# A change to a kernel

A Trainium2 kernel in Tile. Each change is traced through the code before it is run; then its result is given, and at the end why.

## The inputs

From the reference program:

~~~python
D_MODEL = 1024
BATCH = 1
SEQ = 256
DEPTH = 2
RWKV_HEADS = 8
RWKV_HEAD_DIM = 64
RWKV_WIDTH = RWKV_HEADS * RWKV_HEAD_DIM
DECAY_LORA = 64
ICLR_LORA = 64
GATE_LORA = 128
RWKV_GN_EPS = 64e-5
RWKV_COLS = 3 * RWKV_WIDTH + DECAY_LORA + ICLR_LORA + GATE_LORA
RWKV_SPLITS = (RWKV_WIDTH, 2 * RWKV_WIDTH, 3 * RWKV_WIDTH, 3 * RWKV_WIDTH + DECAY_LORA, 3 * RWKV_WIDTH + DECAY_LORA + ICLR_LORA)
NSA_Q_HEADS = 8
NSA_KV_HEADS = 2
NSA_GROUP = NSA_Q_HEADS // NSA_KV_HEADS
NSA_HEAD_DIM = 64
NSA_WIDTH = NSA_Q_HEADS * NSA_HEAD_DIM
CMP_STRIDE = 16
CMP_BLOCK = 2 * CMP_STRIDE
CMP_HIDDEN = 256
SEL_BLOCK = 64
SEL_TOPK = 16
WINDOW = 512
Q_BLOCK = 128
FORCE_SCORE = 1e4
NEG_INF = -1e30
ROPE_THETA = 500000.0
ROPE_DIM = NSA_HEAD_DIM // 4
KV_COLS = 6 * NSA_KV_HEADS * NSA_HEAD_DIM
NSA_GATE_COLS = 3 * NSA_Q_HEADS
MERGE_COLS = 2 * D_MODEL
IN_COLS = RWKV_COLS + NSA_WIDTH + KV_COLS + NSA_GATE_COLS + MERGE_COLS
N_EXPERTS = 16
N_GROUPS = 4
TOP_K = 2
D_EXPERT = 512
~~~

The reference program's inputs, by name, type and shape:

~~~text
x: float32 [1, 256, 1024]
c: float32 [1, 1024]
w_ada: float32 [2, 1024, 6144]
b_ada: float32 [2, 6144]
norm_g: float32 [2, 2, 1024]
w_in: float32 [2, 1024, 5144]
b_in: float32 [2, 5144]
rwkv_mu: float32 [2, 1792]
rwkv_w0: float32 [2, 512]
rwkv_w2: float32 [2, 64, 512]
rwkv_a0: float32 [2, 512]
rwkv_a2: float32 [2, 64, 512]
rwkv_g2: float32 [2, 128, 512]
rwkv_k_k: float32 [2, 512]
rwkv_k_a: float32 [2, 512]
rwkv_r_k: float32 [2, 8, 64]
rwkv_gn_g: float32 [2, 512]
rwkv_gn_b: float32 [2, 512]
qk_norm_g: float32 [2, 4, 64]
cmp_pos: float32 [2, 2, 32, 64]
cmp_w1: float32 [2, 2, 2048, 256]
cmp_w2: float32 [2, 2, 256, 64]
w_up_rwkv: float32 [2, 512, 1024]
w_up_nsa: float32 [2, 512, 1024]
w_out: float32 [2, 1024, 1024]
router_w: float32 [1024, 16]
router_b: float32 [16]
exp_w_gate: float32 [2, 16, 1024, 512]
exp_w_up: float32 [2, 16, 1024, 512]
exp_w_down: float32 [2, 16, 512, 1024]
~~~

## The kernel

This version passes the check below. Parts that the changes do not touch are left out, as marked.

~~~python
import itertools
import math
from contextlib import ExitStack, contextmanager
import numpy as np
import concourse.bass as bass
import concourse.tile as tile
from concourse import mybir
from concourse._compat import with_exitstack
F32 = mybir.dt.float32
F32R = mybir.dt.float32r
I32 = mybir.dt.int32
AF = mybir.ActivationFunctionType
ALU = mybir.AluOpType
AX = mybir.AxisListType
T = 256
D = 1024
L = 2
NK = D // 128
NE = 16
FIRST = (4, 5, 12, 13)
CAPS = (32,) * 5 + (64,) * 6 + (96,)
UNITS = (((0, 32), (1, 32), (2, 32), (3, 32)), ((11, 96), (4, 32)), ((5, 64), (6, 64)), ((7, 64), (8, 64)), ((9, 64), (10, 64)))
LATER = 0
PW = (1, 2, 4, 12)
STEPS = "x0 p0 x1 p1 a i0 a i1 k c0 a b x2 p2 h0 i2 a c1 x3 h1 p3 i3 a q0 z c2 c3 q1 m4 r"
K = dict(mlo=0, olo=0, at='a', pt='a', ss='v', ch=0, kp='v', bon='p', al='v', ysq='p', ya='p', yc='v', tha='p', ar='p', m='v', rsq='a', rope='p', ps=(2, 2, 2, 1, 1), mab=(0, 0, 0))
MS, MP, MQ = K["mab"]
XB = 4
SQV = 0
DUM = 0
RA_N, RB_N, RC_N, RE_N = 3, 5, 8, 2
NEG = -1e30
TINY = float(np.finfo(np.float32).tiny)
DEC = 0.5 * math.exp(-0.5)
GELU_C = math.sqrt(2.0 / math.pi)
MAGIC = float(0x5F3759DF)
V_ADA, V_NG, V_BIN, V_MU, V_W0, V_A0, V_KK, V_KA, V_RK, V_GNG, V_GNB, V_BM, V_C = (
    0, 48, 64, 78, 92, 96, 100, 104, 108, 112, 116, 120, 136)
NV = 144
C_ID, C_TRI, C_IO, C_LOW, C_KEY = 0, 128, 256, 512, 528
NC = 544
C_B64, C_SM, C_AM, C_CM, C_B8, C_LM, C_BM, C_DJ, C_RM, C_COS, C_SIN, C_CC, C_CS, C_RI, C_ST = (
    0, 128, 384, 640, 768, 896, 1088, 1096, 1104, 1360, 1376, 1392, 1400, 1408, 1410)
NR_ = 1442
R_B, R_G = 0, 1304
NR = 1304 + 256
M_WA, M_G2, M_C2, M_CP, M_WG = 0, 512, 1024, 1280, 1312
NM = 1312 + 192
def _rope(pos):
    inv = np.power(np.float32(500000.0), -np.arange(8, dtype=np.float32) * np.float32(2.0) / np.float32(16))
    ang = pos.astype(np.float32)[:, None] * inv[None, :].astype(np.float32)
    return np.cos(ang).astype(np.float32), np.sin(ang).astype(np.float32)
def _constants():
# ... lines 54 to 85 left out
    c[:32, C_CC:C_CC + 8] = np.tile(co, (2, 1))
    c[:32, C_CS:C_CS + 8] = np.tile(si, (2, 1))
# ... lines 88 to 92 left out
def tile_trunk(ctx: ExitStack, tc: tile.TileContext, a: dict, layers=L, dump=None):
    nc = tc.nc
    ve, ac, po, pe, sp = nc.vector, nc.scalar, nc.gpsimd, nc.tensor, nc.sync
    dump = dump or (lambda *x: None)
    cst = ctx.enter_context(tc.tile_pool(name="cst", bufs=1))
    ringa = ctx.enter_context(tc.tile_pool(name="ringa", bufs=RA_N, reuse_waits="tile"))
    lay = ctx.enter_context(tc.tile_pool(name="lay", bufs=1))
    tn = ctx.enter_context(tc.tile_pool(name="tn", bufs=2))
    phase = {}
    def psum_phase(name, **bufs):
        if phase:
            phase["stack"].close()
        phase["stack"] = ExitStack()
        phase["pool"] = phase["stack"].enter_context(
            tc.tile_pool(name="ps" + name, bufs=2, space=bass.MemoryType.PSUM, reuse_waits="tile"))
        phase["bufs"] = bufs
    def ps(tag):
        return phase["pool"].tile([128, 512], F32, name="ps_" + tag, tag=tag, bufs=phase["bufs"][tag])
    C = cst.tile([128, NC], F32, name="C")
    ac.dma_start(C[:, 0:128], a["cst"][:, 0:128])
    ident = C[:, C_ID:C_ID + 128]
    ones = cst.tile([128, 128], F32, name="ones")
    ve.memset(ones, 1.0)
    part32 = cst.tile([128, 1], F32, name="part32")
    ve.memset(part32, 1.0 / 32)
    mhalf = cst.tile([128, 1], F32, name="mhalf")
    ve.memset(mhalf, -0.5)
    xT = cst.tile([128, NK, T], F32, name="xT")
    rw = cst.tile([128, NK * NE + NE], F32, name="rw")
    @contextmanager
    def later(n):
        tc.cur_priority += n
        yield
        tc.cur_priority -= n
    def load(name, *idx, pool=None):
        w = (pool or ringa).tile([128, 2048], F32, name="w", tag="w")
        src = a[name]
        for i in idx:
            src = src[i]
        sp.dma_start(w, src)
        return w
    def rsqrt_n(x, n, pool, parts=128):
        it = pool.tile([128, n], I32, name="rs_i", tag=f"rs_i{n}", bufs=2)[:parts]
        h = pool.tile([128, n], F32, name="rs_h", tag=f"rs_h{n}", bufs=2)[:parts]
        t = pool.tile([128, n], F32, name="rs_t", tag=f"rs_t{n}", bufs=2)[:parts]
# ... lines 138 to 141 left out
        for i in range(3):
            ve.tensor_mul(t, y, y)
            ve.tensor_mul(t, t, h)
            y2 = pool.tile([128, n], F32, name="rs_y", tag=f"rs_y{n}_{i % 2}", bufs=2)[:parts]
# ... lines 146 to 148 left out
    def rsqrt(x, n, pool, parts=128):
        if n not in PW:
            return rsqrt_n(x, n, pool, parts)
        y = pool.tile([128, n], F32, name="rs", tag=f"rs{n}")[:parts]
        persist["pow"] = po.tensor_tensor(y, x, mhalf[:parts].to_broadcast([parts, n]), op=ALU.pow)
        return y
    ENG = {"p": po, "v": ve, "a": ac}
    def cp(e, out, x):
        if e == "a":
            ac.activation(out, x, AF.Copy)
        else:
            ENG[e].tensor_copy(out, x)
    def sqr(e, out, x):
        if e == "a":
            ac.activation(out, x, AF.Square)
        else:
            ENG[e].tensor_mul(out, x, x)
    def bc(ap, shape):
        return ap.to_broadcast(shape)
    def load_vec(l, e=ac):
        v = lay.tile([128, NV], F32, name="vec", tag="vec", bufs=2)
        e.dma_start(v, a["vec"][l])
        return v
    def ada_begin(v):
        cs = lay.tile([128, NK], F32, name="cs", tag="cs")
        ac.activation(cs, v[:, V_C:V_C + 8], AF.Tanh, scale=0.5)
        ve.tensor_scalar(cs, cs, 0.5, 0.5, op0=ALU.mult, op1=ALU.add)
        ve.tensor_mul(cs, cs, v[:, V_C:V_C + 8])
        return cs
    def ada_piece(l, ci, mod, v, crow, pool):
        for j in range(4):
            w = pool.tile([128, D], F32, name="wa", tag="wa")
            sp.dma_start(w, a["ada"][l, ci, j // 2, :, (j % 2) * D:(j % 2) * D + D])
            o = 4 * ci + j
            ve.tensor_tensor_reduce(w, w, crow, 1.0, 0.0, op0=ALU.mult, op1=ALU.add, accum_out=mod[:, o:o + 1])
        ve.tensor_add(mod[:, ci * 4:ci * 4 + 4], mod[:, ci * 4:ci * 4 + 4], v[:, V_ADA + ci * 4:V_ADA + ci * 4 + 4])
    def sumsq(p, d, sq):
        ac.activation(sq, xT[:, d, :], AF.Square)
        j = 32 * (d % 4)
        pe.matmul(p[j:j + 32, 0:T], lhsT=ones[:, 0:32], rhs=sq, start=(d < 4), stop=(d >= 4), skip_group_check=True)
    def sumsq_end(p, r):
        ac.activation(r, p[:, 0:T], AF.Copy)
        p = ps("tr")
        for tt in range(2):
            pe.matmul(p[:, tt:tt + 1], lhsT=r[:, tt * 128:tt * 128 + 128], rhs=part32, start=True, stop=True)
        return p
    def norm_rs(p):
        ms = tn.tile([128, 2], F32, name="ms", tag="ms")
        ve.tensor_scalar(ms, p[:, 0:2], 1.0 / D, 1e-6, op0=ALU.mult, op1=ALU.add)
        return rsqrt(ms, 2, tn)
    def norm_gain(v, which, mod, sc0):
        G = tn.tile([128, NK], F32, name="ng", tag="ng")
        for i in (0, 4):
            o = V_NG + 8 * which + i
            ve.scalar_tensor_tensor(G[:, i:i + 4], mod[:, sc0 + i:sc0 + i + 4], 1.0, v[:, o:o + 4], op0=ALU.add, op1=ALU.mult)
        return G
    def rs_rows(rs):
        pr = ps("tr")
        for tt in range(2):
            pe.matmul(pr[:, tt * 128:tt * 128 + 128], lhsT=rs[:, tt:tt + 1].to_broadcast([128, 128]), rhs=ident,
                      start=True, stop=True)
        return pr
    def norm_apply(h2, pr, G, mod, sh0, room):
        for k in range(NK):
            t = room[k // 4][:, k % 4]
            sh = mod[:, sh0 + k:sh0 + k + 1]
            ve.scalar_tensor_tensor(t, xT[:, k, :], G[:, k:k + 1], pr[:, 0:T], op0=ALU.mult, op1=ALU.mult)
            ac.activation(h2[0][:, k, :], t, AF.Identity, bias=sh)
            ve.scalar_tensor_tensor(h2[1][:, k, :], t, sh, h2[0][:, k, :].bitcast(F32), op0=ALU.add, op1=ALU.subtract)
    def split(hi, lo, x, e=ve):
        ac.activation(hi, x, AF.Copy)
        e.tensor_sub(lo, x, hi.bitcast(F32))
    def split_w(pool, w, e=ve):
        wh, wl = [pool.tile([128, NK, 128], F32R, name=f"w2{i}", tag=f"w2{i}") for i in range(2)]
        split(wh, wl, w, e)
        return wh, wl
    def mm3(out, w2, x2, ks=range(NK)):
        for j in range(2):
            for k in ks:
                for i in range(2 - j):
                    pe.matmul(out, lhsT=w2[i][:, k, :], rhs=x2[j][:, k, :], start=(k == ks[0] and not (i or j)),
                              stop=(k == ks[-1] and j == 1), skip_group_check=True)
    persist = {}
    psum_phase("A0", **dict(zip(("mm", "tr", "rw", "sq", "rc"), K["ps"])))
    v = load_vec(0, sp)
    sp.dma_start(xT, a["x"])
    cs = ada_begin(v)
    mod = lay.tile([128, 48], F32, name="mod", tag="mod", bufs=2)
    with tc.tile_pool(name="start", bufs=8, reuse_waits="tile") as start:
        csx = start.tile([128, NK, 32], F32, name="csx", tag="csx", bufs=1)
        ve.tensor_copy(csx, bc(cs.unsqueeze(2), [128, NK, 32]))
        x2 = start.tile([128, NK, T], F32, name="x2", tag="x2", bufs=1)
        ac.activation(x2, xT, AF.Square)
        sq = start.tile([128, T], F32, name="sq", tag="sq", bufs=1)
        ve.tensor_reduce(sq, x2.rearrange("p k t -> p t k"), axis=AX.X, op=ALU.add)
        pss = ps("sq")
        for tt in range(2):
            pe.matmul(pss[:, tt:tt + 1], lhsT=sq[:, tt * 128:tt * 128 + 128], rhs=ones[:, 0:1], start=True, stop=True)
        persist["pr"] = rs_rows(norm_rs(pss))
        for ci in (2, 0, 3, 1):
            p = ps("mm")
            for r in range(2):
                w = load("ada0", ci, r, pool=start)
                for j in range(4):
                    pe.matmul(p[32 * j:32 * j + 32, :], lhsT=csx[:, 4 * r + j], rhs=w[:, 512 * j:512 * j + 512],
                              start=(r == 0), stop=(r == 1), skip_group_check=True)
            rows_ = start.tile([128, 512], F32, name="adar", tag="adar", bufs=2)
            ac.activation(rows_, p, AF.Copy)
            p = ps("rw")
            for j in range(4):
                pe.matmul(p[:, j:j + 1], lhsT=rows_[:, 128 * j:128 * j + 128], rhs=part32, start=True, stop=True)
            ve.tensor_add(mod[:, ci * 4:ci * 4 + 4], p[:, 0:4], v[:, V_ADA + ci * 4:V_ADA + ci * 4 + 4])
    persist["mod"], persist["vec"] = mod, v
    ve.tensor_copy(C[0:1, 128:129], mod[0:1, 0:1])
    sp.dma_start(C[:, 128:], a["cst"][:, 128:NC])
    for l in range(layers):
        mod, v = persist["mod"], persist["vec"]
        persist["pow0"] = persist["pow"]
        todo = [(l, ci, mod, v) for ci in range(4, 12)]
        if l + 1 < layers:
            mod2, v2 = lay.tile([128, 48], F32, name="mod", tag="mod", bufs=2), load_vec(l + 1)
            persist["mod"], persist["vec"] = mod2, v2
            todo += [(l + 1, ci, mod2, v2) for ci in range(4)]
        def pair(name, pool):
            return [pool.tile([128, NK, T], F32R, name=f"{name}{i}", tag=f"{name}{i}") for i in range(2)]
        h2 = pair("h2", lay)
        P = ExitStack()
        adp = P.enter_context(tc.tile_pool(name=f"adp{l}", bufs=2, reuse_waits="tile"))
        wk = P.enter_context(tc.tile_pool(name=f"wk{l}", bufs=1, reuse_waits="tile"))
        wsp = P.enter_context(tc.tile_pool(name=f"wsp{l}", bufs=2, reuse_waits="tile"))
        def parts(k, n):
            return [wsp.tile([128, 1024], F32R, name=f"w2{i}", tag=f"w2{i}")[:, 0:k * n].rearrange("p (k n) -> p k n", k=k)
                    for i in range(2)]
        R = lay.tile([128, NR_], F32, name="R", tag="R")
# ... lines 283 to 285 left out
        row = wk.tile([128, NR], F32, name="row")
        mis = wk.tile([128, NM], F32, name="mis")
# ... lines 288 to 292 left out
        hv = wk.tile([128, 8], F32, name="hv")
        ve.tensor_scalar(hv, v[:, V_W0:V_W0 + 8], 0.5, None, op0=ALU.mult)
        hka = wk.tile([128, 8], F32, name="hka")
        ve.tensor_scalar(hka[:, 0:4], v[:, V_KA:V_KA + 4], 0.5, None, op0=ALU.mult)
        ve.tensor_scalar(hka[:, 4:8], v[:, V_KA:V_KA + 4], -0.5, 1.0, op0=ALU.mult, op1=ALU.add)
        omu = wk.tile([128, 28], F32, name="omu")
        ve.tensor_scalar(omu[:, 0:14], v[:, V_MU:V_MU + 14], -1.0, 1.0, op0=ALU.mult, op1=ALU.add)
        ve.tensor_mul(omu[:, 14:28], omu[:, 0:14], v[:, V_BIN:V_BIN + 14])
        hbm = wk.tile([128, 16], F32, name="hbm")
        ve.tensor_scalar(hbm, v[:, V_BM:V_BM + 16], 0.5, None, op0=ALU.mult)
        yaT = wk.tile([128, 4, T], F32, name="yaT")
        win = persist.pop("win", {})
        def wcol(ci, l=l, win=win):
            if ci not in win:
                win[ci] = load("win", l, ci).rearrange("p (k n) -> p k n", k=4 if 8 <= ci < 12 else NK)
            return win[ci]
        NA = ExitStack()
        nka = NA.enter_context(tc.tile_pool(name=f"nka{l}", bufs=1, reuse_waits="tile", side="right"))
        RP = ExitStack()
        rk3 = RP.enter_context(tc.tile_pool(name=f"ri{l}", bufs=1, reuse_waits="tile", side="right"))
        rk2 = RP.enter_context(tc.tile_pool(name=f"rk{l}", bufs=1, reuse_waits="tile", side="right"))
        RQ = ExitStack()
        rk1 = RQ.enter_context(tc.tile_pool(name=f"rp{l}", bufs=1, reuse_waits="tile"))
        def rt(shape, name, bufs=1, dt=F32):
            return (rk3 if name in ("Xs", "TT", "Tm", "Al") else rk2).tile([128] + shape, dt, name=name, tag=name, bufs=bufs)
        def rp(shape, name, bufs=1, dt=F32):
            return rk1.tile([128] + shape, dt, name=name, tag=name, bufs=bufs)
# ... lines 320 to 338 left out
        crow = lay.tile([128, D], F32, name="crow", tag="crow")
# ... lines 340 to 346 left out
        TL = rp([T], "TL")
# ... lines 348 to 366 left out
        def channels(p):
            cols = [((2 + 3 * p + i) // 2, 128 * ((2 + 3 * p + i) % 2)) for i in range(3)]
            xr, xk, xv = rp([T], "xr", XB), rp([T], "xk", XB), rp([T], "xv", XB)
            proj(cols[0], p, xr)
            proj(cols[1], 4 + p, xk)
            proj(cols[2], 8 + p, xv)
            xs[p] = xr, xk, xv
        def prep(p):
# ... lines 375 to 389 left out
            GP = rt([4, 65], "GP", 2)
# ... lines 391 to 420 left out
            BK = rp([4, 128], "BK", 1)
# ... lines 422 to 424 left out
            AR, AT, RB = ARs[p % 2], ATs[p % 2], RBs[p % 2]
# ... lines 426 to 441 left out
            SC = rt([4, 256], "SC", 2)
# ... lines 443 to 455 left out
            UV = rt([4, 128], "UV", 2)
# ... lines 457 to 466 left out
        def inverse(p, AR, AT, RB, SC, UV, bkt, GP, gT, bon):
            heads = [slice(64 * h, 64 * h + 64) for h in range(2)]
            def products(p, x, y):
                for c in range(4):
                    for s in heads:
                        pe.matmul(p[s, c * 64:c * 64 + 64], lhsT=x[s, c, :], rhs=y(s, c), start=True, stop=True,
                                  skip_group_check=True)
                return p[:, 0:256].rearrange("p (c n) -> p c n", c=4)
            def turned(x):
                p = products(ps("rw"), x, lambda s, c: ident[s, s])
                y = rt([4, 64], "Tm", 2)
                ac.activation(y, p, AF.Copy)
                return y
# ... lines 480 to 489 left out
            AB = rt([8, 4, 8], "AB", 1)
            ac.activation(AB.rearrange("p s c t -> p (s c t)"), pab[:, 0:256], AF.Copy)
            X = rt([4, 8], "X", 2)
# ... lines 493 to 497 left out
            TT = rt([4, 64], "TT", 2)
# ... lines 499 to 501 left out
            for li in range(3):
# ... lines 503 to 510 left out
                TT = TTn
# ... lines 512 to 514 left out
        def chain(p, TTd, AR, AT, RB, SC, UV, bkt, GP, gT, bon):
            S = None
            pRY, pUS = ps("sq"), ps("rc")
            pR, pY = pRY[:, 0:256], pRY[:, 256:512]
            for c in range(4):
# ... lines 520 to 561 left out
                if c < 3:
                    S = Sn
# ... lines 564 to 587 left out
        def ada_step():
            if todo:
                ada_piece(*todo.pop(0), crow, adp)
        merged = iter(range(16))
        def merges(n):
            for j in itertools.islice(merged, n):
                w = wcol(12 + j // 2)
                p = ps("mm")
                w2 = parts(NK, 128)
                split(*w2, w[:, :, 128 * (j % 2):128 * (j % 2) + 128])
                mm3(p[:, 0:T], w2, h2)
                ac.activation(mth[:, j, :], p[:, 0:T], AF.Tanh, scale=0.5, bias=hbm[:, j:j + 1])
        def nt(shape, name, bufs=1, dt=F32, pool=None):
            return (pool or nka).tile([128] + shape, dt, name=name, tag=name, bufs=bufs)
        QK = nt([2, 12, 64], "QK")
        KC = nt([2, 256], "KC")
        VS = nt([2, 2, 128], "VS")
        GT = nt([2, 24], "GT")
        def tok(p, w2, k0, kn, n):
            for tt in range(2):
                for k in range(k0, k0 + kn):
                    for i, j in ((0, 0), (1, 0), (0, 1)):
                        pe.matmul(p[tt][:, 0:n], lhsT=h2[j][:, k, tt * 128:tt * 128 + 128], rhs=w2[i][:, k - k0, :],
                                  start=(k == 0 and not (i or j)), stop=(k == NK - 1 and j == 1), skip_group_check=True)
        def rows2(o, n):
            return row[:, o:o + n].unsqueeze(1).to_broadcast([128, 2, n])
# ... lines 614 to 616 left out
        KCZ = nt([2, 32], "KCZ")
        VC = nt([4, 64], "VC")
# ... lines 619 to 638 left out
        def compressed():
            p = [ps("mm") for _ in range(2)]
            for k0, kn in ((0, 3), (3, 3), (6, 2)):
                w2 = parts(kn, 280)
                split(w2[0][:, :, 0:256], w2[1][:, :, 0:256], wcol(7)[:, k0:k0 + kn])
                split(w2[0][:, :, 256:280], w2[1][:, :, 256:280], wgt[:, k0:k0 + kn])
                tok(p, w2, k0, kn, 280)
            for tt in range(2):
                ve.tensor_add(KC[:, tt], p[tt][:, 0:256], row[:, R_B:R_B + 256])
                ve.tensor_add(GT[:, tt], p[tt][:, 256:280], row[:, R_B + 1280:R_B + 1304])
            ac.activation(GT, GT, AF.Tanh, scale=0.5)
            ve.tensor_scalar(GT, GT, 0.5, 0.5, op0=ALU.mult, op1=ALU.add)
        def blocks():
            for i in range(2):
# ... lines 653 to 661 left out
                for g in range(2):
                    for q in range(2):
                        src = kv4[64 * g:64 * g + 64, :, :, q]
                        e = ve if q == 0 else po
                        e.tensor_copy(blk[64 * q:64 * q + 64, 0:8, g, 0:15], src[:, :, 0:15])
                        e.tensor_copy(blk[64 * q:64 * q + 64, 8:16, g, 0:15], src[:, :, 1:16])
                ve.tensor_add(blk[:, :, :, 0:15], blk[:, :, :, 0:15],
                              cpos[:, i, :].unsqueeze(2).unsqueeze(3).to_broadcast([128, 16, 2, 15]))
        def project(j):
# ... lines 671 to 676 left out
            for tt in range(2):
                if j:
                    ve.tensor_add(QK[:, tt, 0:8].rearrange("p h d -> p (h d)"), p[tt], rb)
                else:
                    p4, r4 = [x.rearrange("p (b i n) -> p b i n", b=2, i=2) for x in (p[tt], rb)]
                    ve.tensor_add(QK[:, tt, 8:12].rearrange("p (b g) d -> p b (g d)", b=2), p4[:, :, 0], r4[:, :, 0])
                    ve.tensor_add(VS[:, tt], p4[:, :, 1], r4[:, :, 1])
        def hidden_rows(i):
            blk = blks[i]
            wc = [load("cmp", l, i, r).rearrange("p (k n) -> p k n", k=8) for r in range(2)]
            ph = ps("mm")
            for k in range(4):
# ... lines 689 to 740 left out
        for step in STEPS.split():
            n = int(step[1:]) if step[1:] else 0
            if step[0] == "a":
                ada_step()
            elif step[0] == "x":
                channels(n)
            elif step[0] == "p":
# ... lines 748 to 752 left out
                if n == 3:
                    RQ.close()
                    mg = P.enter_context(tc.tile_pool(name=f"mg{l}", bufs=1, reuse_waits="tile"))
                    mth = mg.tile([128, 16, T], F32, name="mth")
                    ybT = mg.tile([128, 4, T], F32, name="ybT")
# ... lines 758 to 777 left out
        NP = ExitStack()
        nkb = NP.enter_context(tc.tile_pool(name=f"nkb{l}", bufs=1, reuse_waits="tile", side="right"))
        def nt(shape, name, bufs=1, dt=F32):
            return nkb.tile([128] + shape, dt, name=name, tag=name, bufs=bufs)
        KZ = nt([2, 2, T], "KZ")
# ... lines 783 to 818 left out
        for g in range(2):
            E = []
            for qt in range(2):
                n = 128 * (qt + 1)
                S_ = nt([4, 2, n], f"S{qt}", 2)
                mx = nt([4, 2], "mx", 2)
                am = R[:, C_AM + 128:C_AM + 256] if qt == 0 else R[:, C_AM:C_AM + 256]
                for r in range(4):
                    h = 4 * g + r
                    p = ps("rw" if r % 2 else "tr")
                    p3 = p[:, 0:2 * n].rearrange("p (b k) -> p b k", b=2)
                    s = slice(64 * (h % 2), 64 * (h % 2) + 64)
# ... lines 831 to 844 left out
                for r in range(4):
                    for b in range(2):
                        if K["ss"] == "a" or (K["ss"] == "x" and b):
                            ac.activation(S_[:, r, b, 0:n], S_[:, r, b, 0:n], AF.Copy, scale=sm_[:, r, b:b + 1])
                        else:
                            ve.tensor_scalar(S_[:, r, b, 0:n], S_[:, r, b, 0:n], sm_[:, r, b:b + 1], None, op0=ALU.mult)
                E.append(S_)
            for hp in range(2):
# ... lines 853 to 855 left out
                for i in range(2):
                    r = 2 * hp + i
                    PT = PTs[:, 768 * i:768 * i + 768].rearrange("p (b n) -> p b n", b=2)
                    for b in range(2):
                        p = ps("rw" if b else "tr")
                        pe.transpose(p[:, 0:128], E[0][:, r, b, 0:128], ident)
                        pe.transpose(p[:, 128:256], E[1][:, r, b, 0:128], ident)
                        pe.transpose(p[:, 256:384], E[1][:, r, b, 128:256], ident)
                        cp("a" if b else K["pt"], PT[:, b, :], p[:, 0:384])
                    pts.append(PT)
                po_ = ps("rc")
# ... lines 867 to 884 left out
        E_ = ExitStack()
        ringb = E_.enter_context(tc.tile_pool(name=f"ringb{l}", bufs=RB_N, reuse_waits="tile", side="right"))
        bg = E_.enter_context(tc.tile_pool(name=f"bg{l}", bufs=1, reuse_waits="tile", side="right"))
        U = ExitStack()
        wsu = U.enter_context(tc.tile_pool(name=f"wsu{l}", bufs=2, reuse_waits="tile", side="right"))
        mx_ = P.enter_context(tc.tile_pool(name=f"mx{l}", bufs=1, reuse_waits="tile"))
        y2, m2 = pair("y2", mx_), pair("h2", lay)
        gmh = tn.tile([128, NK], F32, name="gmh", tag="gmh")
        ve.tensor_scalar(gmh, mod[:, 16:24], 0.5, None, op0=ALU.mult)
        wu = [load("up", l, i, pool=ringb).rearrange("p (k n) -> p k n", k=4) for i in range(4)]
        wo = [load("wout", l, q, pool=ringb).rearrange("p (k n) -> p k n", k=NK) for q in range(4)]
        units = [[(FIRST[0], 64), (FIRST[1], 64)], [(FIRST[2], 64), (FIRST[3], 64)]]
        units += [[(("s", q), n) for q, n in u] for u in UNITS]
        chunks = [(e, m, r) for u in units for m in range(3) for r in range(2) for e, n in u]
        loaded, places_, done = {}, {}, [0]
        slots = []
        def expert(e):
            if isinstance(e, int):
                return e
            if e not in places_:
                q = e[1]
                places_[e] = nc.values_load(order[0:1, q:q + 1], engines=(mybir.EngineType.SP,), min_val=0, max_val=NE - 1)
            return places_[e]
        def fetch(n=0):
            done[0] += n
            while len(loaded) < min(done[0] + len(slots), len(chunks)):
                i = len(loaded)
                e, m, r = chunks[i]
                w = slots[i % len(slots)].tile([128, 2048], F32, name="w", tag="w")
                sp.dma_start(w, a["exp"][l, expert(e), m, r])
                loaded[chunks[i]] = w
        for k in range(4):
            split(y2[0][:, k, :], y2[1][:, k, :], yaT[:, k, :])
            split(y2[0][:, 4 + k, :], y2[1][:, 4 + k, :], ybT[:, k, :])
        for j in range(NK):
            p = ps("mm")
            w2 = [wsu.tile([128, NK, 128], F32R, name=f"w2{i}", tag=f"w2{i}") for i in range(2)]
            for i in range(2):
                ks = slice(4 * i, 4 * i + 4)
                split(w2[0][:, ks], w2[1][:, ks], wu[2 * (j // 4) + i][:, :, (j % 4) * 128:(j % 4) * 128 + 128])
                mm3(p[:, i * 256:i * 256 + 256], w2, y2, range(4 * i, 4 * i + 4))
            ms_ = wsp.tile([128, 1024], F32, name="ms_", tag="w20")
# ... lines 927 to 932 left out
        ringc = E_.enter_context(tc.tile_pool(name=f"ringc{l}", bufs=RC_N, reuse_waits="tile"))
        slots += [ringa] * RA_N + [ringc] * RC_N + [ringb] * RB_N
        fetch()
        G2 = lay.tile([128, NK], F32, name="G2", tag="G2")
        ve.scalar_tensor_tensor(G2, mod[:, 32:40], 1.0, v[:, V_NG + 8:V_NG + 16], op0=ALU.add, op1=ALU.mult)
        hb = lay.tile([128, 1408], F32, name="hb", tag="R")
# ... lines 939 to 942 left out
        ht = bg.tile([128, 2, D], F32, name="ht", tag="ht")
# ... lines 944 to 947 left out
        lg = tn.tile([128, 128], F32, name="lg", tag="nt1")
# ... lines 949 to 951 left out
        lb = lay.tile([128, 16], F32, name="lb", tag="lb")
        ac.activation(lb, pl[:, 0:16], AF.Copy)
        ss = tn.tile([128, 2, 4], F32, name="ss", tag="ss")
        for d in range(NK):
            w = wo[d // 2]
            p = ps("mm")
            mm3(p[:, 0:T], split_w(wsu, w[:, :, (d % 2) * 128:(d % 2) * 128 + 128], po if K["olo"] and d % K["olo"] == 2 else ve), m2)
            ve.scalar_tensor_tensor(xT[:, d, :], p[:, 0:T], gmh[:, d:d + 1], xT[:, d, :], op0=ALU.mult, op1=ALU.add)
            if d % 2:
# ... lines 961 to 965 left out
                junk = [tn.tile([128, T], F32, name="nt1", tag="nt1") for _ in range(2)]
                ac.activation(junk[0], p[:, 0:256], AF.Square, accum_out=ss[:, 0, d // 2:d // 2 + 1])
                if SQV:
                    ve.tensor_copy(junk[1], p[:, 256:512])
                    ve.tensor_tensor_reduce(junk[1], junk[1], p[:, 256:512], 1.0, 0.0, op0=ALU.mult, op1=ALU.add,
                                        accum_out=ss[:, 1, d // 2:d // 2 + 1])
                else:
                    ac.activation(junk[1], p[:, 256:512], AF.Square, accum_out=ss[:, 1, d // 2:d // 2 + 1])
                ac.activation(ht[:, :, d * 128 - 128:d * 128 + 128], p.rearrange("p (a n) -> p a n", a=2), AF.Copy)
            for tt in range(2):
                pe.matmul(pL[:, 16 * tt:16 * tt + 16], lhsT=xT[:, d, tt * 128:tt * 128 + 128], rhs=rwg[:, d, :],
                          start=(d == 0 and tt == 0), stop=(d == NK - 1), skip_group_check=True)
        U.close()
        dump(f"xm{l}", xT)
        mo = E_.enter_context(tc.tile_pool(name=f"mo{l}", bufs=1, reuse_waits="tile"))
        def mt(shape, name, bufs=1, dt=F32):
            return mo.tile([128] + shape, dt, name=name, tag=name, bufs=bufs)
        gfh = mt([NK], "gfh")
        ve.tensor_scalar(gfh, mod[:, 40:48], 0.5, None, op0=ALU.mult)
        ms = tn.tile([128, 2], F32, name="ms", tag="ms")
# ... lines 986 to 1008 left out
        def ranks(x, m, name):
            xi, xj = x.unsqueeze(3).to_broadcast([128, m, 4, 4]), x.unsqueeze(2).to_broadcast([128, m, 4, 4])
            o = 32 * (m - 2)
            gt, eq = [scr[:, o + i * 16 * m:o + (i + 1) * 16 * m].rearrange("p (m i j) -> p m i j", m=m, i=4) for i in range(2)]
            ve.tensor_tensor(gt, xj, xi, op=ALU.is_gt)
            ve.tensor_tensor(eq, xj, xi, op=ALU.is_equal)
            low = C[:, C_LOW:C_LOW + 16].rearrange("p (i j) -> p i j", i=4).unsqueeze(1).to_broadcast([128, m, 4, 4])
            ve.tensor_mul(eq, eq, low)
            ve.tensor_add(gt, gt, eq)
            r = hs[:, 384 + 8 * (m - 2):384 + 8 * (m - 2) + 4 * m].rearrange("p (m i) -> p m i", i=4)
            ve.tensor_reduce(r, gt, axis=AX.X, op=ALU.add)
            return r
# ... lines 1021 to 1027 left out
        def low_part(q):
            for tt in range(2):
                ve.scalar_tensor_tensor(htl[:, tt, 256 * q:256 * q + 256], ht[:, tt, 256 * q:256 * q + 256], rs[:, tt:tt + 1],
                                        hth[:, tt, 256 * q:256 * q + 256].bitcast(F32), op0=ALU.mult, op1=ALU.subtract)
# ... lines 1032 to 1053 left out
        ys = lay.tile([128, 2, 512], F32R, name="ys", tag="crow")
        xeA = mt([NK, T], "xeA")
        xeB = bg.tile([128, 2, D], F32, name="xeB", tag="ht").rearrange("p a n -> p (a n)").rearrange("p (k t) -> p k t", k=NK)
        xes = [xeA, xeB]
        iota = C[:, C_IO:C_IO + 256]
        def gather(OH, xe, n=T):
            for kq in range(4):
                p = ps("rw")
                for k in range(2):
                    kk_ = 2 * kq + k
                    for i, h in enumerate((hth, htl)):
                        for tt in range(2):
                            pe.matmul(p[:, k * 256:k * 256 + n], lhsT=h[:, tt, kk_ * 128:kk_ * 128 + 128], rhs=OH[:, tt, 0:n],
                                      start=(i == 0 and tt == 0), stop=(i == 1 and tt == 1), skip_group_check=True)
                for k in range(2):
                    kk_ = 2 * kq + k
                    ac.activation(xe[:, kk_, 0:n], p[:, k * 256:k * 256 + n], AF.Identity, scale=G2[:, kk_:kk_ + 1],
                                  bias=mod[:, 24 + kk_:25 + kk_])
        def first(x, i):
            return x.rearrange("p t (a e) -> p t a e", a=2)[:, :, i, 4:6]
        def blocks_of(i):
            if i < 2:
                return [(first(rkp, i), first(wt, i), 2, 64)]
            u = UNITS[i - 2]
            if len({n for _, n in u}) == 1:
                q, n = u[0]
                return [(srt[:, 0:2, q:q + len(u)], srt[:, 2:4, q:q + len(u)], len(u), n)]
            return [(srt[:, 0:2, q:q + 1], srt[:, 2:4, q:q + 1], 1, n) for q, n in u]
        OHs = {}
        def pick(us, xe, then=None):
            OH = mt([2, 256], "OH", 1, F32R)
            o = 0
            for i in us:
                OHs[i] = OH[:, :, o:o + 128]
                for rk, _, m, n in blocks_of(i):
                    out = OH[:, :, o:o + m * n].rearrange("p t (e s) -> p t e s", e=m)
                    made = ve.tensor_tensor(out, iota[:, 0:n].unsqueeze(1).unsqueeze(1).to_broadcast([128, 2, m, n]),
                                            rk.unsqueeze(3).to_broadcast([128, 2, m, n]), op=ALU.is_equal)
                    o += m * n
            if then:
                with tc.issue_after(made.ins):
                    then()
            gather(OH, xe, o)
        def spread(OW, sw, put):
            pw = ps("tr")
            for tt in range(2):
                pe.transpose(pw[:, tt * 128:tt * 128 + 128], OW[:, tt], ident)
            if sw is not None:
                ve.tensor_reduce(sw, pw[:, 0:T], axis=AX.X, op=ALU.add)
            for out, sl in put:
                ve.tensor_scalar(out, pw[sl, 0:T], 0.0, None, op0=ALU.is_gt)
        def prepare(i):
            OW = mt([2, 128], "OW")
            o = 0
            for _, w, m, n in blocks_of(i):
                ve.tensor_mul(OW[:, :, o:o + m * n].rearrange("p t (e s) -> p t e s", e=m),
                              OHs[i][:, :, o:o + m * n].bitcast(F32).rearrange("p t (e s) -> p t e s", e=m),
                              w.unsqueeze(3).to_broadcast([128, 2, m, n]))
                o += m * n
            spread(OW, sws[i % 2], ((ohTs[i % 2], slice(0, 128)),))
        def gated(p_g, p_u, sw, h):
            for i in range(2):
                o = slice(256 * i, 256 * i + 256)
                ac.activation(h[:, o], p_g[:, o], AF.Tanh, scale=0.5)
                ve.scalar_tensor_tensor(h[:, o], h[:, o], 1.0, p_g[:, o], op0=ALU.add, op1=ALU.mult)
                ve.scalar_tensor_tensor(h[:, o], p_u[:, o], sw, h[:, o], op0=ALU.mult, op1=ALU.mult)
        def turn(h, parts, hsT):
            for i in range(2):
                p = ps("tr")
                for f in range(2):
                    pe.transpose(p[:, f * parts:f * parts + parts], h[:, 256 * i + f * 128:256 * i + f * 128 + 128],
                                 ident[0:parts, 0:parts])
                ac.activation(hsT[:, 2 * i:2 * i + 2].rearrange("p f s -> p (f s)"), p[:, 0:2 * parts], AF.Copy)
        def scatter(p, cols, pss=None, store=False):
            split(ys[:, 0], ys[:, 1], p)
            for j in range(0, len(cols), 2):
                p = ps("rw")
                for i, (d, o, ohT) in enumerate(cols[j:j + 2]):
# ... lines 1132 to 1141 left out
        def lanes(i):
            o = 0
            for e, n in units[i]:
                for w in (64,) if n == 64 else (32,) * (n // 32):
                    yield e, o, w
                    o += w
        def hidden(i):
            xe = xes[(i // 2) % 2]
            pg, pu = ps("mm"), ps("mm")
            for m, p in ((0, pg), (1, pu)):
                for r in range(2):
                    for k in range(4 * r, 4 * r + 4):
                        for e, o, n in lanes(i):
                            w = loaded[e, m, r].rearrange("p (k n) -> p k n", k=4)
                            x = 128 * (i % 2) + o
                            mm = pe.matmul(p[o:o + n, :], lhsT=xe[:, k, x:x + n], rhs=w[:, k % 4, :],
                                           start=(k == 0), stop=(k == NK - 1), skip_group_check=True)
                    fetch(len(units[i]))
                if behind:
                    with tc.issue_after(mm.ins):
                        behind.pop(0)()
            gated(pg, pu, sws[i % 2], hs)
        def down(i, hsT):
            p2 = [ps("mm"), ps("mm")]
            for r in range(2):
                for g, n in itertools.product(range(2), repeat=2):
                    for e, o, m in lanes(i):
                        w = loaded[e, 2, r].rearrange("p (k n) -> p k n", k=2)
                        pe.matmul(p2[n][o:o + m, :], lhsT=hsT[:, 2 * r + g, o:o + m],
                                  rhs=w[:, g, n * 512:n * 512 + 512], start=(r + g == 0), stop=(r + g == 2), skip_group_check=True)
                fetch(len(units[i]))
            return p2
        lo, hi = slice(0, 64), slice(64, 128)
        def rest(xe):
            with tc.If(nc.values_load(over[0:1, 0:1], min_val=0, max_val=4 * NE) > 0):
                rounds = nc.values_load(over[0:1, 0:1], min_val=0, max_val=4 * NE)
                rk2 = mt([2, 16], "rk2")
                ve.tensor_sub(rk2, rkp, cap.unsqueeze(1).to_broadcast([128, 2, 16]))
                with tc.For_i(0, rounds, 1):
                    key, one = hx[:, 0:16], hx[:, 16:32]
                    ve.scalar_tensor_tensor(key, left, 16.0, iota[:, 0:16], op0=ALU.mult, op1=ALU.add)
                    ve.tensor_reduce(hx[:, 32:33], key, axis=AX.X, op=ALU.max)
                    ve.tensor_scalar(one, key, hx[:, 32:33], None, op0=ALU.is_equal)
                    ve.tensor_mul(key, one, iota[:, 0:16])
                    ve.tensor_reduce(hx[:, 33:34], key, axis=AX.X, op=ALU.add)
                    number = mt([1], "number", dt=I32)
                    ve.tensor_copy(number, hx[:, 33:34])
                    e = nc.values_load(number[0:1, 0:1], engines=(mybir.EngineType.SP,), min_val=0, max_val=NE - 1)
                    wl = {(m, r): load("exp", l, e, m, r, pool=ringb if m or r else ringe) for m in range(3) for r in range(2)}
                    rw2 = hx[:, 64:128].rearrange("p (x t e) -> p x t e", x=2, t=2)
                    ve.tensor_mul(rw2[:, 0], rk2, one.unsqueeze(1).to_broadcast([128, 2, 16]))
                    ve.tensor_mul(rw2[:, 1], wt, one.unsqueeze(1).to_broadcast([128, 2, 16]))
                    mine = hx[:, 40:44].rearrange("p (x t) -> p x t", x=2)
                    ve.tensor_reduce(mine, rw2, axis=AX.X, op=ALU.add)
                    ve.scalar_tensor_tensor(left, one, -64.0, left, op0=ALU.mult, op1=ALU.add)
                    ve.scalar_tensor_tensor(rk2, one.unsqueeze(1).to_broadcast([128, 2, 16]), -64.0, rk2, op0=ALU.mult, op1=ALU.add)
                    OH = mt([2, 256], "OH", 1, F32R)
                    OW = scr[:, 0:256].rearrange("p (a s) -> p a s", a=2)
                    for tt in range(2):
                        ve.tensor_scalar(OH[:, tt, 0:64], iota[:, 0:64], mine[:, 0, tt:tt + 1], None, op0=ALU.is_equal)
                        for i in range(2):
                            ve.tensor_scalar(OW[:, tt, 64 * i:64 * i + 64], iota[:, 0:64], mine[:, 0, tt:tt + 1],
                                             mine[:, 1, tt:tt + 1], op0=ALU.is_equal, op1=ALU.mult)
                    gather(OH, xe, 64)
                    ohTx = mt([2, T], "OH", 1, F32R)
                    po.memset(ohTx.bitcast(F32), 0.0)
                    spread(OW, sws[2], ((ohTx[lo, 0], lo), (ohTx[hi, 1], hi)))
                    p = ps("mm")
                    for k in range(NK):
                        for m in range(2):
                            w = wl[m, k // 4].rearrange("p (k n) -> p k n", k=4)
                            pe.matmul(p[64 * m:64 * m + 64, :], lhsT=xe[:, k, 0:64], rhs=w[:, k % 4, :],
                                      start=(k == 0), stop=(k == NK - 1), skip_group_check=True)
                    gated(p[0:64], p[64:128], sws[2][0:64], scr[0:64])
                    turn(scr[0:64], 64, hsTs[1])
                    p = ps("mm")
                    for f in range(4):
                        w = wl[2, f // 2].rearrange("p (k n) -> p k n", k=2)
                        for m in range(2):
                            pe.matmul(p[64 * m:64 * m + 64, :], lhsT=hsTs[1][:, f, :], rhs=w[:, f % 2, 512 * m:512 * m + 512],
                                      start=(f == 0), stop=(f == 3), skip_group_check=True)
                    scatter(p, [(d, 128 * (d % 4), ohTx[:, d // 4]) for d in range(NK)])
# ... lines 1224 to 1253 left out
        ringe = E_.enter_context(tc.tile_pool(name=f"ringe{l}", bufs=RE_N, reuse_waits="tile"))
        slots += [ringe] * RE_N
        fetch()
        pick((0, 1), xes[0], lambda: [low_part(q) for q in range(1, 4)])
        prepare(0)
        sort()
        behind = []
        for i in range(len(units)):
            last = i == len(units) - 1
            hidden(i)
            if last:
                if l + 1 < layers:
                    persist["win"] = {ci: load("win", l + 1, ci).rearrange("p (k n) -> p k n", k=NK) for ci in range(RA_N - 1)}
                rest(xes[1 - (i // 2) % 2])
            turn(hs, 128, hsTs[0])
            p2 = down(i, hsTs[0])
            if last and l + 1 < layers:
                persist["win"][RA_N - 1] = load("win", l + 1, RA_N - 1).rearrange("p (k n) -> p k n", k=NK)
            if not last:
                if i % 2:
                    pick([j for j in (i + 1, i + 2) if j < len(units)], xes[((i + 1) // 2) % 2])
                prepare(i + 1)
            pss = ps("mm") if last and l + 1 < layers else None
            def half(n, i=i, p2=p2, pss=pss, store=last and l + 1 == layers):
                scatter(p2[n], [(d, 128 * (d % 4), ohTs[i % 2]) for d in range(4 * n, 4 * n + 4)], pss, store)
            behind += [lambda n=n, h=half: h(n) for n in range(2)]
            if last:
                while behind:
                    behind.pop(0)()
            if pss is not None:
                persist["rs"] = norm_rs(sumsq_end(pss, xes[0][:, 0, :]))
        E_.close()
        if l + 1 < layers:
            psum_phase(f"A{l + 1}", **dict(zip(("mm", "tr", "rw", "sq", "rc"), K["ps"])))
            persist["pr"] = rs_rows(persist["rs"])
        dump(f"xo{l}", xT)
    phase["stack"].close()
def _layout(inp):
# ... lines 1292 to 1294 left out
    def col(v, n):
        return v.reshape(n, 128).T
    vec, rows, mis, win, cmpw, up, out = [], [], [], [], [], [], []
    for l in range(L):
        b = f["b_in"][l]
# ... lines 1300 to 1311 left out
        cols += [w[:, 2304:3072], w[:, 1792:2304], w[:, 3096:].reshape(D, 2, 8, 128).transpose(0, 2, 1, 3).reshape(D, 2048)]
        wl = np.concatenate(cols, axis=1)
        narrow = wl.reshape(NK, 128, 20, 256).transpose(2, 1, 0, 3).reshape(20, 128, 2048)
        wide = wl[:, 2048:3072].reshape(2, 4, 128, 2, 512).transpose(3, 0, 2, 1, 4).reshape(4, 128, 2048)
        win.append(np.concatenate([narrow[:8], wide, narrow[12:]]))
        mis.append(np.concatenate([
            np.concatenate([f["rwkv_w2"][l], f["rwkv_a2"][l]], axis=0), f["rwkv_g2"][l],
# ... lines 1319 to 1324 left out
        out.append(f["w_out"][l].reshape(NK, 128, 4, 256).transpose(2, 1, 0, 3).reshape(4, 128, 2048))
    r["vec"], r["row"], r["mis"], r["win"] = (np.stack(z) for z in (vec, rows, mis, win))
    r["cmp"], r["up"], r["out"] = (np.stack(z) for z in (cmpw, up, out))
    r["ada0"] = f["w_ada"][0, :, 0:2048].reshape(2, 4, 128, 4, 512).transpose(3, 0, 2, 1, 4).reshape(4, 2, 128, 2048)
    r["ada"] = f["w_ada"].reshape(L, D, 12, 2, 2, 128).transpose(0, 2, 3, 5, 4, 1).reshape(L, 12, 2, 128, 2048)
    r["c"] = f["c"]
    r["router"] = np.concatenate([f["router_w"].reshape(NK, 128, NE).transpose(1, 0, 2).reshape(128, NK * NE),
                                  np.broadcast_to(f["router_b"], (128, NE))], axis=1)
    r["exp"] = np.stack([f["exp_w_gate"].reshape(L, NE, 2, 4, 128, 512).transpose(0, 1, 2, 4, 3, 5).reshape(L, NE, 2, 128, 2048),
                         f["exp_w_up"].reshape(L, NE, 2, 4, 128, 512).transpose(0, 1, 2, 4, 3, 5).reshape(L, NE, 2, 128, 2048),
                         f["exp_w_down"].reshape(L, NE, 2, 2, 128, D).transpose(0, 1, 2, 4, 3, 5).reshape(L, NE, 2, 128, 2048)],
# ... lines 1336 to 1338 left out
def kernel(**inputs):
# ... lines 1340 to 1343 left out
    a = {k[3:]: nc.dram_tensor(k, v.shape, mybir.dt.from_np(v.dtype), kind="ExternalInput").ap() for k, v in arrays.items()}
    w_out = a.pop("out")
    a["wout"] = w_out
    a["out"] = nc.dram_tensor("y", (128, NK, T), F32, kind="ExternalOutput").ap()
# ... lines 1348 to 1353 left out
~~~

## The check

Each version is built for the chip and then run in the instruction-level simulator with its race detector on. The run must end, and the outputs must be finite and agree with the reference within bounds. A version can fail by a data race, a semaphore race, a deadlock, NaN or inf, wrong values, a read of memory that it has not written, or a refusal by the build. The simulator fills memory that was never written with NaN and refuses most reads of bytes that still belong to an earlier tile. Tile gives a tile its slot at its first write; tiles of one tag take their slots in the order in which the code first writes them, while other ready work may be reordered; a deadlock over slots is found when the kernel is built.

## Change 1, to the kernel above

~~~diff
--- before.py
+++ after.py
@@ -19,7 +19,7 @@
 NE = 16
 FIRST = (4, 5, 12, 13)
 CAPS = (32,) * 5 + (64,) * 6 + (96,)
-UNITS = (((0, 32), (1, 32), (2, 32), (3, 32)), ((11, 96), (4, 32)), ((5, 64), (6, 64)), ((7, 64), (8, 64)), ((9, 64), (10, 64)))
+UNITS = (((11, 96), (4, 32)), ((5, 64), (6, 64)), ((7, 64), (8, 64)), ((9, 64), (10, 64)), ((0, 32), (1, 32), (2, 32), (3, 32)))
 LATER = 0
 PW = (1, 2, 4, 12)
 STEPS = "x0 p0 x1 p1 a i0 a i1 k c0 a b x2 p2 h0 i2 a c1 x3 h1 p3 i3 a q0 z c2 c3 q1 m4 r"
@@ -910,7 +910,8 @@
             while len(loaded) < min(done[0] + len(slots), len(chunks)):
                 i = len(loaded)
                 e, m, r = chunks[i]
-                w = slots[i % len(slots)].tile([128, 2048], F32, name="w", tag="w")
+                late = len(chunks) - len(chunks) % len(slots)
+                w = slots[i % len(slots) if i < late else RA_N + i - late].tile([128, 2048], F32, name="w", tag="w")
                 sp.dma_start(w, a["exp"][l, expert(e), m, r])
                 loaded[chunks[i]] = w
         for k in range(4):
@@ -1263,12 +1264,10 @@
             hidden(i)
             if last:
                 if l + 1 < layers:
-                    persist["win"] = {ci: load("win", l + 1, ci).rearrange("p (k n) -> p k n", k=NK) for ci in range(RA_N - 1)}
+                    persist["win"] = {ci: load("win", l + 1, ci).rearrange("p (k n) -> p k n", k=NK) for ci in range(RA_N)}
                 rest(xes[1 - (i // 2) % 2])
             turn(hs, 128, hsTs[0])
             p2 = down(i, hsTs[0])
-            if last and l + 1 < layers:
-                persist["win"][RA_N - 1] = load("win", l + 1, RA_N - 1).rearrange("p (k n) -> p k n", k=NK)
             if not last:
                 if i % 2:
                     pick([j for j in (i + 1, i + 2) if j < len(units)], xes[((i + 1) // 2) % 2])
~~~

### Trace

1. Hunks in order.
   - `UNITS` moves the four-expert unit from first place to last.
   - `fetch` adds `late` and sends chunks from `late` onward to `slots[RA_N + i - late]`. This touches tag `w` in ringa, ringc, ringb and ringe.
   - In the last unit, all `RA_N` = 3 next-layer `win` tiles are loaded into ringa before `rest`, and the load after `down` is removed.

2. Chunk count. The two FIRST units hold 2 experts each, giving 2*3*2 = 12 chunks apiece, numbers 0..23. The four two-expert units of the new UNITS take 24..71. The four-expert unit is now `i` = 6 and takes 72..95. The total is 96. Its chunks are m0 72..79, m1 80..87, m2r0 88..91 and m2r1 92..95.

3. Slot map. The first `fetch()` sees 3+8+5 = 16 slots, so `late` = 96 and chunks 0..15 go to slots 0..15. After `slots += [ringe] * RE_N` there are 18 slots and `late` = 96 - 6 = 90. Chunks 16 and 17 go to ringe. A middle round, 36..53, goes 3 to ringa, 8 to ringc, 5 to ringb and 2 to ringe. The last full round is 72..74 ringa, 75..82 ringc, 83..87 ringb, 88 and 89 ringe. Chunks 90..95 index slots 3..8, all ringc.

4. Do the late chunks in ringc lock? After m0r0 of unit 6, done = 76 and chunks 90..93 are requested. They take the places of 75..78. Chunk 75 has been read; 76..78 are read by m0r1, whose operands 76..79 are already loaded. Chunks 94 and 95 replace 79 and 80, and 80 is read in m1r0. No matmul that frees these places needs a chunk from 90 up, so the SP queue only waits. This closes without a cycle.

5. Are the three early `win` tiles safe in ringa? They replace 72, 73 and 74, all m0r0 tiles read by `hidden(6)` before the loads. Nothing from 90 up uses ringa now. `persist["win"]` has keys 0..2 as before, so this part is sound.

6. What does `rest` need from the rings? It loads with `pool=ringb if m or r else ringe`: five tiles in ringb and one, (0,0), in ringe. Ringb holds 83..87, which are m0/m1 tiles (83 in m1r0, 84..87 in m1r1), all read in `hidden(6)`. Those five are free.

7. Is a ringe place free? Both places hold 88 and 89, which by step 2 are (e, 2, 0) for the first two experts of the last unit. Their reader is `w = loaded[e, 2, r]...` in `down(i, hsT)`, called after `rest` and after `turn(hs, 128, hsTs[0])`. The old order had 84..95 for the last unit, so 88 and 89 were m1r0, read inside `hidden` before `rest`. The new order loses that.

8. Can `down` run before the ringe load in `rest`? Its output is `p2 = [ps("mm"), ps("mm")]`, first written after the two `ps("mm")` tiles of `rest`, and tiles of one tag get their places in code order. The `tc.If` block is scheduled as one unit, so `down` cannot slip between its instructions. The ringe load needs 88 or 89 released; release needs the `down` matmuls; those need their `mm` places after the block's own `mm` tiles. The block's projection matmuls need `wl[0, 0]`, which is the waiting load. The cycle is closed. Being skipped at run time does not help, since places are assigned when the block is built.

9. Remaining places. `pick` at `i` = 5 covers `[6]`, with four 32-wide blocks, o = 128. `rest` gets `xes[0]` while unit 6 uses `xes[1]`, since (6//2)%2 = 1. `prepare(6)` uses parity 0. The 96-wide expert is still split by `lanes` into three 32-wide pieces plus the other expert's one, at partitions 0, 32, 64 and 96. `expert` still keys by q, and the chunks in the first two fetches belong to FIRST, needing no `order` value. The omitted lines of `sort` and `scatter` cannot be judged, but nothing in the printed change alters their sizes.

10. Weighing. The late ringc placement and the ringa loads close in steps 4 and 5. The ringe load in `rest` meets two tiles whose last readers stand behind it, as step 8 shows, on any schedule. The forecast is a deadlock over slots, met while the kernel is built in layer 0.

Verdict before the run: it deadlocks (chance of passing: 5 in 100).

### Result

The version deadlocked.

~~~text
DeadlockException: Deadlock detected!
Tile R_5755 (needed by I-5846, InstDMACopy from kernel.py::337) is waiting for a slot of tag 'R' (without tag= or offset=, a tile's tag is its name) of pool 'lay' (bufs=1); all of that tag's slots are held by hb_3777.
Tile w_5487 (needed by I-5441, BassTileConditionalBlock from kernel.py::1177) is waiting for a slot of tag 'w' (without tag= or offset=, a tile's tag is its name) of pool 'ringe0' (bufs=2); all of that tag's slots are held by w_5248, w_5250.
Tile crow_5848 (needed by I-5849, InstDMACopy from kernel.py::340) is waiting for a slot of tag 'crow' (without tag= or offset=, a tile's tag is its name) of pool 'lay' (bufs=1); all of that tag's slots are held by ys_4158.
Tile w_6151 (needed by I-6152, InstDMACopy from kernel.py::132) is waiting for a slot of tag 'w' (without tag= or offset=, a tile's tag is its name) of pool 'ringa' (bufs=3); all of that tag's slots are held by w_5421, w_5423, w_5425.
If the tiles on a line above must be live at the same time, raise bufs= for their tag or give some of them another tag.
  line 1347, in kernel: with tile.TileContext(nc) as tc:
~~~

## Trying a fix

Steps 7 and 8 found this fault: `w_5487` of the block waits in `ringe0`, held by `w_5248` and `w_5250`, chunks 88 and 89. Moving the four-expert unit last in `UNITS` set it off. The repair needs a place whose reader precedes `rest`; ringc's two spare places give one.

~~~diff
--- before.py
+++ after.py
@@ -1189,5 +1189,5 @@
                     ve.tensor_copy(number, hx[:, 33:34])
                     e = nc.values_load(number[0:1, 0:1], engines=(mybir.EngineType.SP,), min_val=0, max_val=NE - 1)
-                    wl = {(m, r): load("exp", l, e, m, r, pool=ringb if m or r else ringe) for m in range(3) for r in range(2)}
+                    wl = {(m, r): load("exp", l, e, m, r, pool=ringb if m or r else ringc) for m in range(3) for r in range(2)}
                     rw2 = hx[:, 64:128].rearrange("p (x t e) -> p x t e", x=2, t=2)
                     ve.tensor_mul(rw2[:, 0], rk2, one.unsqueeze(1).to_broadcast([128, 2, 16]))
~~~

Ringc has eight places. Chunks 90 to 95 take six, all fetched during `hidden(6)`; the other two hold 81 and 82, read in m1r0 before `rest`. The block's sixth weight tile therefore needs nothing from `down`, and its other five replace 83 to 87. No pool grows. The remaining risk is a fault hidden by the deadlock, such as one in the left-out `sort` or `scatter` lines; the other three waits in the message look like consequences. Chance of passing: 88 in 100.

The patched version passed the check.

The run confirms that one place drawn from `ringc` ends the deadlock and that the left-out lines hide no second fault the check can find; the patched version was not run on a chip. The patch cures the fault for the check and keeps all of change 1, giving up no part of it. The slot map in `fetch` is another place to mend, untested.

## Why change 1 failed

Tiles of one tag get their places in code order, and a Tile `If` is scheduled as one unit, so a tile loaded inside the block needs a place whose last reader does not have to wait for the block. A reader that stands after the block in the code is fatal where it depends on the block, as `down` does here through its `mm` places, and no other place of the tag can come free.

In the kernel before the change the last unit's chunks were 84..95, so 88 and 89 were `(m=1, r=0)`, read inside `hidden` before `rest`. That alone protected the `ringe` load.

On a chip. The build stops while the instructions are being ordered, so no program exists and nothing reaches a chip.

The trace in hindsight. The forecast was right, by the true cause. Steps 7 and 8 decided it and hold: the holders' reader is `down`, and the `mm` places close the cycle. Step 9 left the omitted lines of `sort` and `scatter` open and rested nothing on them. The message confirms layer 0. The patched version keeps the late ringc placement and the three early `win` loads, which bears out steps 4 and 5 for the check.

To carry over. When the order or size of work units changes in a kernel whose ring slots follow a running chunk number, recompute which chunks each ring holds at every load that borrows a ring out of turn, and check that, for each tile it borrows, one held tile's last reader can run without waiting for that load or for the block that contains it.
